# A change to a kernel

A Trainium2 kernel in raw Bass. Each change is traced through the code before it is run; then its result is given, and at the end why.

## The inputs

From the reference program:

~~~python
D_MODEL = 1024
BATCH = 1
SEQ = 512
DEPTH = 1
DEC_BATCH = 8
DEC_SEQ = 4
PAST_LEN = 4096
PAGE_SIZE = 128
S5_WIDTH = D_MODEL // 2
S5_GROUP = 16
S5_GROUPS = S5_WIDTH // S5_GROUP
S5_STATE = 64
RET_HEADS = 4
RET_DK = D_MODEL // 8
RET_DV = D_MODEL // 8
RET_WIDTH = RET_HEADS * RET_DV
RET_CHUNK = 128
MIX_WIDTH = S5_WIDTH + RET_WIDTH
IN_WIDTH = S5_WIDTH + RET_HEADS * (2 * RET_DK + 2 * RET_DV)
IN_SPLITS = (S5_WIDTH,
             S5_WIDTH + RET_HEADS * RET_DK,
             S5_WIDTH + 2 * RET_HEADS * RET_DK,
             S5_WIDTH + 2 * RET_HEADS * RET_DK + RET_WIDTH)
D_FF = ((8 * D_MODEL // 3 + 255) // 256) * 256
N_MOD = 9
ROPE_BASE = 10000.0
EPS = 1e-6
kernel_name = 'hymba_s5_retnet_macaron_adaln_step'
~~~

The reference program's inputs, by name, type and shape:

~~~text
x_prompt: float32 [1, 512, 1024]
x_sample: float32 [8, 4, 1024]
state_ssm_re: float32 [1, 8, 32, 64]
state_ssm_im: float32 [1, 8, 32, 64]
state_ret: float32 [1, 8, 4, 128, 128]
c_prompt: float32 [1, 1024]
c_sample: float32 [8, 1024]
w_ada: float32 [1, 1024, 9216]
b_ada: float32 [1, 9216]
norm_ffn1: float32 [1, 1024]
ffn1_w_in: float32 [1, 1024, 5632]
ffn1_w_out: float32 [1, 2816, 1024]
norm_mix: float32 [1, 1024]
w_in_mix: float32 [1, 1024, 2560]
s5_lambda_re: float32 [1, 32, 64]
s5_lambda_im: float32 [1, 32, 64]
s5_log_dt: float32 [1, 32]
s5_b_re: float32 [1, 32, 64, 16]
s5_b_im: float32 [1, 32, 64, 16]
s5_c_re: float32 [1, 32, 16, 64]
s5_c_im: float32 [1, 32, 16, 64]
s5_d: float32 [1, 512]
s5_w_glu: float32 [1, 512, 1024]
w_out_mix: float32 [1, 1024, 1024]
norm_ffn2: float32 [1, 1024]
ffn2_w_in: float32 [1, 1024, 5632]
ffn2_w_out: float32 [1, 2816, 1024]
w_ada_final: float32 [1024, 2048]
b_ada_final: float32 [2048]
norm_final: float32 [1024]
~~~

## The kernel

This version passes the check below. Parts that the changes do not touch are left out, as marked.

~~~python
from contextlib import ExitStack, contextmanager
import numpy as np
import concourse.bass as bass
from concourse import mybir
F32, F32R = mybir.dt.float32, mybir.dt.float32r
ALU, ACT = mybir.AluOpType, mybir.ActivationFunctionType
P = 128
D_MODEL, SEQ, DEC_BATCH, DEC_SEQ, PAST_LEN = 1024, 512, 8, 4, 4096
D_FF = ((8 * D_MODEL // 3 + 255) // 256) * 256
EPS = 1e-6
DT = D_MODEL // P
HALVES = 2
HP, HS = SEQ // 2, DEC_BATCH * DEC_SEQ // 2
HALF = HP + HS
NS = DEC_BATCH * DEC_SEQ
TOK = SEQ + NS
# ... lines 17 to 21 left out
CT, NT, SEG = 4, 16, 128
ADA_BLOCKS, ADA_UNITS, ADA_N = 22, 4, 512
MOD_TILES = ADA_BLOCKS * 4
SH1, SC1, G1, SH2, SC2, G2, SH3, SC3, G3, SHF, SCF = range(0, MOD_TILES, DT)
# ... lines 26 to 52 left out
class Steps:
    def __init__(self, eng, sem):
        self.eng, self.sem, self.base, self.k = eng, sem, 0, 0
# ... lines 56 to 60 left out
    def step(self, ins):
        self.mark(ins)
        self.wait()
    @contextmanager
    def loop(self, start, end, per):
        before = self.base + self.k
        with self.eng.Fori(start, end) as i:
            self.base, self.k = (i - start) * per + before, 0
            yield i
            assert self.k == per, (self.k, per)
        self.base, self.k = before + (end - start) * per, 0
def build(nc, a):
    with ExitStack() as ctx:
        def sb(name, shape, dt=F32):
            return ctx.enter_context(nc.sbuf_tensor(name, shape, dt))
        sems = {}
        def sem(name):
            if name not in sems:
                sems[name] = ctx.enter_context(nc.semaphore(name))
            return sems[name]
        x = sb("x", [P, DT, HALVES, HALF])
        h_hi = sb("h_hi", [P, DT, HALVES, HALF], F32R)
# ... lines 83 to 91 left out
        sumsq, root = (sb(n, [P, HALVES, HALF]) for n in ("sumsq", "root"))
        rms = sb("rms", [P, 6])
        hs32 = root[:].rearrange("p h n -> p (h n)")[:, 0:DT * NS].rearrange("p (t h n) -> p t h n", t=DT, h=HALVES)
        gs = [sb(f"gs{s}", [P, HALVES, HS]) for s in range(2)]
        tmp = [sb(f"tmp{s}", [P, HALVES, HALF]) for s in range(2)]
        h32 = [sb(f"h32_{s}", [P, HALVES, HALF]) for s in range(2)]
        s5r, s5lam, s5beta, s5pow = sb("s5r", [P, NT]), sb("s5lam", [P, 2, NT]), sb("s5beta", [P, 2, NT]), sb("s5pow", [P, 2, 8, NT])
        s5t = sb("s5t", [P, 8, NT])
# ... lines 100 to 114 left out
        proj = sb("proj", [P, 20, TOK])
        bus = sb("bus", [P, 2, NT, NS])
        norm_tmp, norm_out = (proj[:, n:n + DT].rearrange("p t (h c) -> p t h c", h=HALVES) for n in (DT, 0))
        sb("hid_rest", [P, 2 * HT * TOK - 20 * TOK - 2 * NT * NS])
        with ExitStack() as e_life:
            et = e_life.enter_context(nc.sbuf_tensor("et", [P, 2, NT, SEG], F32))
        with ExitStack() as late:
            def lsb(name, shape):
                return late.enter_context(nc.sbuf_tensor(name, shape, F32))
# ... lines 124 to 128 left out
        with ExitStack() as life:
            ada_raw = [life.enter_context(nc.sbuf_tensor(f"ada_raw{u}", [P, 2, ADA_N], F32)) for u in range(ADA_UNITS)]
            ada_hi = [life.enter_context(nc.sbuf_tensor(f"ada_hi{u}", [P, 2, ADA_N], F32R)) for u in range(2)]
            ada_lo = [life.enter_context(nc.sbuf_tensor(f"ada_lo{u}", [P, 2, ADA_N], F32R)) for u in range(2)]
        with ExitStack() as life:
            def rsb(name, shape):
                return life.enter_context(nc.sbuf_tensor(name, shape, F32))
# ... lines 136 to 141 left out
        with ExitStack() as life:
            def rsb(name, shape):
                return life.enter_context(nc.sbuf_tensor(name, shape, F32))
            ks = rsb("ks", [P, TOK])
            vt, kt = rsb("vt", [P, 5, DV]), rsb("kt", [P, 5, DK])
            sc = rsb("sc", [P, 10 * P])
            scs = rsb("scs", [NS, NS])
            hc = rsb("hc", [P, HC_N])
            s0, sn = rsb("s0", [P, DEC_BATCH, DV]), rsb("sn", [P, DEC_BATCH, DV])
            qm = rsb("qm", [P, DEC_BATCH, NS])
            on = rsb("on", [P, 5, DV])
# ... lines 153 to 158 stand in the diff
        acc = [ctx.enter_context(nc.psum_tensor(f"acc{s}", [P, 2, 512], F32)) for s in range(2)]
        pn = ctx.enter_context(nc.psum_tensor("pn", [P, 2, 512], F32))
        pa = ctx.enter_context(nc.psum_tensor("pa", [P, 512], F32))
        pt = ctx.enter_context(nc.psum_tensor("pt", [P, 512], F32))
        def prmv(name):
            return prm[:, PRM[name][0]:PRM[name][1]]
# ... lines 165 to 168 left out
        def prompt(t):
            return t[:, :, 0:HP]
        def sample(t):
            return t[:, :, HP:HALF]
# ... lines 173 to 183 left out
            return (acc[0][:, 0, 0:SEQ], acc[0][:, 1, 0:3 * P], acc[1][:, 0, 0:2 * P], acc[0][:, 1, 3 * P:4 * P])[t]
        raw_in = [sem(f"raw_in{s}") for s in range(2)]
        hi_ready = [sem(f"hi_ready{s}") for s in range(2)]
        lo_ready = [sem(f"lo_ready{s}") for s in range(2)]
# ... lines 188 to 199 stand in the diff
        h_hi_ready = [sem("h_hi_even"), sem("h_hi_odd")]
        h_lo_ready = [sem("h_lo_even"), sem("h_lo_odd")]
        hs_ready, hs_hi_ready, hs_lo_ready, scaled = sem("hs_ready"), sem("hs_hi_ready"), sem("hs_lo_ready"), sem("scaled")
        hid_hi_ready, hid_lo_ready = sem("hid_hi_ready"), sem("hid_lo_ready")
# ... lines 204 to 206 left out
        s5_angle, s5_exp, s5_trig, bbar_ready, bbar_turned, lb_ready = (sem(n) for n in (
            "s5_angle", "s5_exp", "s5_trig", "bbar_ready", "bbar_turned", "lb_ready"))
# ... lines 209 to 229 left out
        def _(sp):
            sp.dma_start(prm[:], a["prm"]).then_inc(prm_in, 16)
            def source(phase):
# ... lines 233 to 235 left out
                if name in ("up", "down"):
                    j = (UP if name == "up" else DOWN).index(phase)
                    return a[f"ffn{1 + j // 2}_{name}"], (j % 2) * n
                return a[name], 2 if phase == PROJ_REST else 0
            def load_unit(phase, i, s, first_use=False):
                src, off = source(phase)
                k = phase[2]
                if not first_use:
# ... lines 244 to 257 stand in the diff
            load_unit(UP[0], 0, 1, first_use=True)
            sp.dma_start(lc[:], a["s5_c"].rearrange("p (t r c) -> p t r c", t=NT, r=2)).then_inc(c_in, 16)
            def load_up(phase, block0, done=0):
                n_ada = 9 if block0 else 0
                if n_ada:
                    if done == 0:
                        load_unit(phase, 0, 0)
                    for u in range(ADA_UNITS):
                        load_ada(block0, u)
                    if done == 0:
                        load_unit(phase, 0, 1)
                    with sp.Fori(1, n_ada) as f:
                        load_unit(phase, f, 0)
                        for u in range(ADA_UNITS):
                            load_ada(f + block0, u)
                        load_unit(phase, f, 1)
                with sp.Fori(n_ada, HT) as f:
# ... lines 275 to 284 left out
            for r in range(2):
                sp.dma_start(flat(tmp[r])[:, 0:NT * 32], a["s5_b"][r]).then_inc(b_in, 16)
# ... lines 287 to 338 left out
        def _(pool):
            st = Steps(pool, pool_step)
            def tt(out, in0, in1, op, moving=False):
                if moving:
                    pool.sem_inc(pool_settled, 1)
                return pool.tensor_tensor(out, in0, in1, op)
            def split_lo(pair, s, k):
                pool.wait_ge(hi_ready[s], pair + 1)
                tt(w_lo[s][:, 0:k], w_raw[s][:, 0:k], w_hi[s][:, 0:k].bitcast(F32), ALU.subtract).then_inc(lo_ready[s], 1)
            def split_pairs(phase, start=0):
                first, n, k = phase
                with pool.Fori(start, n) as i:
                    split_lo(i + first, 0, k)
                    split_lo(i + first, 1, k)
            def norm_lo(j):
                for i in range(DT // 2):
                    pool.wait_ge(h_hi_ready[0], DT // 2 * j + i + 1)
                    tt(prompt(h_lo[:, 2 * i]), prompt(norm_out[:, 2 * i]), prompt(h_hi[:, 2 * i]).bitcast(F32), ALU.subtract)\
                        .then_inc(h_lo_ready[0], 1)
            def normed_phase(j, phase):
                split_lo(phase[0], 0, phase[2])
# ... lines 360 to 370 stand in the diff
            split_pairs(UP[1])
            split_pairs(DOWN[1])
            normed_phase(1, PROJ_U)
            pool.sem_inc(xi_ready, 2)
            def segment(ct, j):
                gi, b = 4 * ct + j, j % 2
                er, ei = et[:, 0, bass.ds(4 * ct, 4), :], et[:, 1, bass.ds(4 * ct, 4), :]
# ... lines 378 to 381 left out
                st.mark(tt(pa_, z[b][:, 0], ei, ALU.mult, moving=True))
                st.step(tt(pb_, z[b][:, 1], er, ALU.mult))
                tt(xc[b][:, 1], pa_, pb_, ALU.add).then_inc(xi_ready, 1)
            def rotate(m, swapped, ct, rotated):
                pool.wait_ge(swapped, ct + 1)
                tile = proj[:, m]
                st.mark(tt(tile, tile, rope[0], ALU.mult, moving=True))
                st.step(tt(swap[:], swap[:], rope[1], ALU.mult))
                tt(tile, tile, swap[:], ALU.add, moving=True).then_inc(rotated, 1)
# ... lines 391 to 414 left out
            def spread_v(h):
# ... lines 416 to 418 left out
                tt(vm[0:NS], vt[0:NS, 4, :].unsqueeze(1).broadcast_to([NS, DEC_BATCH, DV]),
                   hsv(h, "bmask")[0:NS].unsqueeze(2).broadcast_to([NS, DEC_BATCH, DV]), ALU.mult, moving=True).then_inc(vm_ready, 1)
            def head(h, split_g=False, last=False):
# ... lines 422 to 427 left out
                tt(h_lo[:, h + 4], tmp[1][:], h_hi[:, h + 4].bitcast(F32), ALU.subtract, moving=True).then_inc(r_lo_ready, 1)
                if split_g:
                    for m in (2 * h, 2 * h + 1):
                        pool.wait_ge(g_hi_ready, m + 1)
                        for n, part in ((HP, prompt), (HS, sample)):
                            at = 0 if part is prompt else SEQ
# ... lines 434 to 437 left out
            with st.loop(0, HEADS // 2, 1) as h:
                head(h, split_g=True)
            for h in range(HEADS // 2, HEADS):
                head(h, last=(h == HEADS - 1))
# ... lines 442 to 448 left out
        def _(act):
            st = Steps(act, act_step)
            def copy(out, in_, scale=1.0):
                return nc.scalar.activation(out, in_, ACT.Copy, scale=scale)
            def split_hi(pair, s, k, first_use=False):
                act.wait_ge(raw_in[s], 16 * pair + 16)
                if not first_use:
# ... lines 456 to 465 stand in the diff
                    act.wait_ge(ada_turned, b)
                copy(ada_row, pa[0:2 * NC_, :]).then_inc(ada_row_ready, 1)
            act.wait_ge(prm_in, 16)
            act_c = h32[0][:, 0, 0:DT * NC_]
# ... lines 470 to 501 stand in the diff
                return nc.scalar.activation(prompt(out), prompt(in_), ACT.Identity, bias=mod[:, m[1], 0:1], scale=mod[:, m[0], 0:1])
            def norm_hi(j, sc, sh):
# ... lines 504 to 516 stand in the diff
                first = phase[0]
                def hidden(f, ada, first_use=False, k_next=DT, split=False):
                    pair = f + first
                    b = f + block0
                    if not split:
                        split_hi(pair, 1, DT)
                    if ada:
                        ada_split(b, 0)
                        ada_split(b, 1)
                    act.wait_ge(acc_ready[0], pair + 1)
                    if not first_use:
                        act.wait_ge(acc_free[1], pair)
                    nc.scalar.activation(tmp[0][:], acc[0][:, :, 0:HALF], ACT.Silu).then_inc(acc_free[0], 1)
                    split_hi(pair + 1, 0, k_next)
                    if ada:
                        ada_split(b, 2)
                        ada_split(b, 3)
                    act.wait_ge(acc_free[1], pair + 1)
                    copy(hid_hi[:, f], h32[0][:]).then_inc(hid_hi_ready, 1)
                    if ada:
# ... lines 537 to 560 left out
            copy(lb[:], pn[:].rearrange("p r (t n) -> p t r n", t=CT)).then_inc(lb_ready, 1)
# ... lines 562 to 599 left out
            def read_bu(ct, j):
# ... lines 601 to 603 left out
                copy(bu[j % 2][:], pn[:].rearrange("p r (t n) -> p r t n", t=4)).then_inc(bu_ready, 1)
            def channel_tile(ct, k_next, first=False, last=False):
# ... lines 606 to 621 left out
                copy(lcs[:], lc[:, bass.ds(4 * ct, 4)]).then_inc(lcs_staged, 1)
# ... lines 623 to 647 left out
            def copy_vk(h):
                if not (isinstance(h, int) and h == 0):
                    act.wait_ge(scores_ready, h)
                copy(vs, proj[:, 4 * h + 6]).then_inc(vs_ready, 1)
                copy(ks[:], proj[:, 4 * h + 5]).then_inc(ks_ready, 1)
            def read_vt(h):
                act.wait_ge(tv_ready, h + 1)
                copy(vt[:, 0:4], acc[1][:, 1].rearrange("p (t n) -> p t n", t=4)).then_inc(vt_ready, 1)
            def gelu(m):
                nc.scalar.activation(proj[:, m], proj[:, m], ACT.Gelu_apprx_tanh).then_inc(gelu_ready, 1)
# ... lines 658 to 660 left out
                copy(sample(h_hi[:, m]), in_s).then_inc(g_hi_ready, 1)
            def head(h, vt_next=True, vk_next=True):
# ... lines 663 to 667 left out
                copy(h_hi[:, h + 4], tmp[1][:]).then_inc(r_hi_ready, 1)
# ... lines 669 to 679 left out
            def glu_tile(i, k_next):
# ... lines 681 to 685 left out
                nc.scalar.activation(tmp[0][:], acc[0][:, :, 0:HALF], ACT.Sigmoid).then_inc(acc_free[0], 1)
                split_hi(pair + 1, 0, k_next)
                act.wait_ge(acc_free[1], pair + 1)
                copy(glu_hi[:, i], h32[0][:]).then_inc(m_hi_ready, 1)
# ... lines 690 to 694 left out
            with act.Fori(1, OUT[1]) as i:
# ... lines 696 to 706 left out
            for i in range(DT // 2):
                odd = 2 * i + 1
                act.wait_ge(scaled, 5 * 3 + i + 2)
                odd_tile((odd + SCF, odd + SHF), x[:, odd], norm_tmp[:, odd]).then_inc(y_odd, 1)
        @block.vector
        def _(dve):
            st = Steps(dve, dve_step)
            v = nc.vector
# ... lines 715 to 721 stand in the diff
                   prmv("bias")[:, bass.ds(4 * b, 4)].unsqueeze(2).broadcast_to([P, 4, NC_]), ALU.add).then_inc(mod_ready, 1)
            def scale_mod(j, sc, blocks):
                dve.wait_ge(mod_ready, blocks)
                gain = prmv("gain")[:, DT * j:DT * j + DT].unsqueeze(2).broadcast_to([P, DT, NC_])
                st.step(v.scalar_tensor_tensor(out=mod[:, sc:sc + DT, :], in0=mod[:, sc:sc + DT, :], scalar=1.0, in1=gain,
                                               op0=ALU.add, op1=ALU.mult))
# ... lines 728 to 730 left out
            def norm_rstd(j):
# ... lines 732 to 734 left out
                ident = prmv("ident")
                v.scalar_tensor_tensor(out=view4(tmp[0]), in0=rms[:, 0:4].unsqueeze(2).broadcast_to([P, 4, P]), scalar=float(D_MODEL),
                                       in1=ident.unsqueeze(1).broadcast_to([P, 4, P]), op0=ALU.mult, op1=ALU.mult)
                v.scalar_tensor_tensor(out=tmp[1][0:HS, :, 0:HS], in0=rms[0:HS, 4:6].unsqueeze(2).broadcast_to([HS, 2, HS]),
# ... lines 739 to 741 left out
            def norm_samples(out, sc, sh):
                rs = pn[:, :, HP:HALF].unsqueeze(1).broadcast_to([P, DT, HALVES, HS])
                st.step(tt(out, x[:, :, :, HP:HALF], rs, ALU.mult))
                for n, op in ((sc, ALU.mult), (sh, ALU.add)):
                    for h in range(HALVES):
# ... lines 747 to 749 left out
                        if n == sc:
                            st.mark(ins)
                    if n == sc:
                        st.wait()
                return ins
            steps = ((0,), (1,), (2, 3), (4, 5), (6, 7))
            def scaled_tiles(tiles):
                lo, n = tiles[0], len(tiles)
                tt(norm_tmp[:, lo:lo + n, :, 0:HP], x[:, lo:lo + n, :, 0:HP],
                   pn[:, :, 0:HP].unsqueeze(1).broadcast_to([P, n, HALVES, HP]), ALU.mult).then_inc(scaled, 1)
# ... lines 760 to 774 stand in the diff
                        even_tile(j, m, norm_out[:, m], sc, sh).then_inc(tile_ready[0], 1)
                        if m:
                            odd_lo(m - 1)
                        else:
                            norm_samples(hs32, sc, sh).then_inc(hs_ready, 1)
                    else:
                        dve.wait_ge(hs_hi_ready, j + 1)
                        tt(h_lo[:, :, :, HP:HALF], hs32, h_hi[:, :, :, HP:HALF].bitcast(F32), ALU.subtract).then_inc(hs_lo_ready, 1)
                odd_lo(DT - 1)
            def up(phase, block0, before_last=None):
                first = phase[0]
                def hidden(f, ada, turned=None):
                    pair = f + first
                    b = f + block0
                    if ada:
                        ada_lo_split(b, 0)
                        ada_lo_split(b, 1)
                        if not (isinstance(f, int) and f == 0):
                            read_mod(b - 1)
                        ada_lo_split(b, 2)
                        ada_lo_split(b, 3)
# ... lines 796 to 799 left out
                    if not (isinstance(f, int) and f == 0):
                        dve.wait_ge(hid_lo_ready, f + HT * UP.index(phase))
                    tt(h32[0][:], tmp[0][:], acc[1][:, :, 0:HALF], ALU.mult).then_inc(acc_free[1], 1)
                    dve.wait_ge(acc_free[1], pair + 1)
                    dve.wait_ge(hid_hi_ready, f + (HT * UP.index(phase) + 1))
                    tt(hid_lo[:, f], h32[0][:], hid_hi[:, f].bitcast(F32), ALU.subtract).then_inc(hid_lo_ready, 1)
                if block0:
                    hidden(0, True)
                    with dve.Fori(1, 9) as f:
                        hidden(f, True)
                    hidden(9, False, turned=block0 + 8)
                    if before_last:
                        before_last()
                    hidden(10, False)
# ... lines 814 to 820 stand in the diff
                tt(gs[s][:].rearrange("p h (b s) -> p h b s", s=DEC_SEQ), sample4(acc[s]),
                   per_seq(mod[:, m + gate_, 1:NC_]), ALU.mult).then_inc(acc_free[s], 1)
                dve.wait_ge(acc_free[s], pair + 1)
# ... lines 824 to 839 stand in the diff
            tt(c_split[:, :, NC_:2 * NC_], h32[0][:, 0, 0:DT * NC_].rearrange("p (t n) -> p t n", n=NC_),
               c_split[:, :, 0:NC_].bitcast(F32), ALU.subtract).then_inc(c_ready, 1)
            ada_lo_split(0, 0)
            ada_lo_split(0, 1)
            lam = prmv("lam").rearrange("p (a t) -> p a t", a=3)
            dve.wait_ge(s5_exp, 1)
            st.mark(tt(s5t[:, 1], lam[:, 0], s5t[:, 0], ALU.mult))
            st.step(tt(s5t[:, 2], lam[:, 1], s5t[:, 0], ALU.mult))
            magic = 1.5 * 2.0 ** 23
            st.step(v.tensor_scalar(s5t[:, 4], s5t[:, 2], float(1 / (2 * np.pi)), magic, ALU.mult, ALU.add))
            st.step(v.tensor_scalar(s5t[:, 4], s5t[:, 4], magic, None, ALU.subtract))
            for part in TWO_PI:
                st.step(v.scalar_tensor_tensor(out=s5t[:, 2], in0=s5t[:, 4], scalar=-part, in1=s5t[:, 2],
                                               op0=ALU.mult, op1=ALU.add))
            st.step(v.tensor_scalar(s5t[:, 2], s5t[:, 2], PI_LOW, -PI_LOW, ALU.min, ALU.max))
            st.step(v.tensor_scalar(s5t[:, 5], s5t[:, 2], -1.0, None, ALU.mult))
            st.step(tt(s5t[:, 3], s5t[:, 2], s5t[:, 5], ALU.max))
# ... lines 857 to 874 stand in the diff
            pr, pi = s5pow[:, 0], s5pow[:, 1]
            t0, t1, t2, t3 = (s5t[:, n] for n in (4, 5, 6, 7))
            def unit_length(k):
                st.mark(tt(t0, pr[:, k], pr[:, k], ALU.mult))
                st.step(tt(t1, pi[:, k], pi[:, k], ALU.mult))
                st.step(tt(t0, t0, t1, ALU.add))
                st.step(v.tensor_scalar(t0, t0, -0.5, 1.5, ALU.mult, ALU.add))
                st.mark(tt(pr[:, k], pr[:, k], t0, ALU.mult))
                st.step(tt(pi[:, k], pi[:, k], t0, ALU.mult))
            def s5_constants():
                dve.wait_ge(s5_trig, 1)
                for k in range(8):
                    if k:
# ... lines 888 to 890 left out
                        st.mark(tt(pr[:, k], t0, t1, ALU.subtract))
                        st.step(v.tensor_scalar(pi[:, k], t2, 2.0, None, ALU.mult))
                    unit_length(k)
                st.mark(tt(s5lam[:, 0], s5r[:], pr[:, 0], ALU.mult))
                st.step(tt(s5lam[:, 1], s5r[:], pi[:, 0], ALU.mult))
                st.mark(tt(t0, lam[:, 0], lam[:, 0], ALU.mult))
                st.mark(tt(t1, lam[:, 1], lam[:, 1], ALU.mult))
                st.step(v.tensor_scalar(t2, s5lam[:, 0], 1.0, None, ALU.subtract))
                st.step(tt(t0, t0, t1, ALU.add))
                st.step(v.reciprocal(t3, t0))
                st.mark(tt(t0, t2, lam[:, 0], ALU.mult))
                st.step(tt(t1, s5lam[:, 1], lam[:, 1], ALU.mult))
                st.step(tt(t0, t0, t1, ALU.add))
                st.step(tt(s5beta[:, 0], t0, t3, ALU.mult))
                st.mark(tt(t0, s5lam[:, 1], lam[:, 0], ALU.mult))
# ... lines 906 to 912 stand in the diff
            def by_tile(t):
                return flat(t)[:, 0:NT * 32].rearrange("p (t c) -> p t c", t=NT)
            br, bi = by_tile(tmp[0]), by_tile(tmp[1])
            beta_r, beta_i = (s5beta[:, n].unsqueeze(2).broadcast_to([P, NT, 32]) for n in range(2))
            st.mark(tt(by_tile(h32[0]), br, beta_r, ALU.mult))
            st.step(tt(by_tile(root), bi, beta_i, ALU.mult))
            st.mark(tt(by_tile(h32[0]), by_tile(h32[0]), by_tile(root), ALU.subtract))
            st.mark(tt(by_tile(h32[1]), br, beta_i, ALU.mult))
            st.step(tt(by_tile(sumsq), bi, beta_r, ALU.mult))
            tt(by_tile(h32[1]), by_tile(h32[1]), by_tile(sumsq), ALU.add).then_inc(bbar_ready, 1)
            st.mark(v.memset(et[:, 0, :, 0:1], 1.0))
            st.step(v.memset(et[:, 1, :, 0:1], 0.0))
            def table(i):
                for k in range(7):
                    n = 2 ** k
                    er, ei = (et[:, r, bass.ds(4 * i, 4), 0:n] for r in range(2))
                    o_r, o_i = (et[:, r, bass.ds(4 * i, 4), n:2 * n] for r in range(2))
                    qr, qi = (s5pow[:, r, k, bass.ds(4 * i, 4)].unsqueeze(2).broadcast_to([P, 4, n]) for r in range(2))
                    u0, u1, u2, u3 = (view4(t)[:, :, 0:n] for t in (tmp[0], tmp[1], root, sumsq))
# ... lines 932 to 950 left out
            def read_y(ct, j):
                gi = 4 * ct + j
                dve.wait_ge(y_ready, gi + 3)
                v.scalar_tensor_tensor(out=proj[:, ct, SEG * j:SEG * (j + 1)], in0=proj[:, ct, SEG * j:SEG * (j + 1)],
                                       scalar=prm[:, bass.ds(ct + PRM["skip"][0], 1)], in1=pa[:, 0:SEG],
                                       op0=ALU.mult, op1=ALU.add).then_inc(y_used, 1)
            def segment(ct, j):
# ... lines 958 to 980 left out
                tt(xc[b][:, 0], u0, u1, ALU.subtract).then_inc(xr_ready, 1)
# ... lines 982 to 1011 left out
            def operands(h):
# ... lines 1013 to 1021 left out
                v.tensor_copy(vt[0:NS, 4], pn[0:NS, 1, DK:DK + DV]).then_inc(kt_ready, 1)
                dve.wait_ge(scores_ready, h + 1)
                at = 0
# ... lines 1025 to 1029 left out
            def head_normed(h):
                dve.wait_ge(spp_ready, h + 1)
                dve.wait_ge(head_stored, 32 * h + 16)
                v.tensor_copy(sp_out[:], pn[:, 0, 0:DV]).then_inc(sp_ready, 1)
                dve.wait_ge(o_ready, h + 1)
                for t in range(5):
                    rows = P if t < 4 else NS
# ... lines 1037 to 1044 left out
                v.scalar_tensor_tensor(out=sn[:].rearrange("p (c b) v -> p c (b v)", c=2),
                                       in0=s0[:].rearrange("p (c b) v -> p c (b v)", c=2), scalar=hsv(h, "g4"), in1=acc[0][:],
                                       op0=ALU.mult, op1=ALU.add).then_inc(sn_ready, 1)
                dve.wait_ge(hrstd_ready, h + 1)
                for t in range(5):
                    rows = P if t < 4 else NS
# ... lines 1051 to 1053 left out
            def gated(h):
# ... lines 1055 to 1058 left out
                tt(sample(tmp[1]), pn[:, 1, 2 * P:2 * P + NS].rearrange("p (h n) -> p h n", h=2),
                   proj[:, 4 * h + 7, SEQ:TOK].rearrange("p (h n) -> p h n", h=2), ALU.mult).then_inc(m32_ready, 1)
# ... lines 1061 to 1094 left out
            def glu_tile(i, first=False):
# ... lines 1096 to 1100 left out
                tt(h32[0][:], tmp[0][:], acc[1][:, :, 0:HALF], ALU.mult).then_inc(acc_free[1], 1)
                dve.wait_ge(acc_free[1], pair + 1)
                dve.wait_ge(m_hi_ready, i + 1)
                tt(glu_lo[:, i], h32[0][:], glu_hi[:, i].bitcast(F32), ALU.subtract).then_inc(m_lo_ready, 1)
# ... lines 1105 to 1121 left out
        def _(pe):
            mm = nc.tensor.matmul
# ... lines 1124 to 1155 left out
            def ada_unit(b, u):
                pe.wait_ge(ada_lo_ready, 4 * b + (u + 1))
# ... lines 1158 to 1164 left out
            def ada_turn(b):
                pe.wait_ge(ada_row_ready, b + 1)
                if not (isinstance(b, int) and b == 0):
                    pe.wait_ge(mod_ready, b)
                for t in range(4):
                    ins = mm(pt[:, NC_ * t:NC_ * (t + 1)], ada_row[:, P * t:P * (t + 1)], prmv("sel")[0:2 * NC_],
# ... lines 1171 to 1179 left out
                return lambda t: pe.wait_ge(sem_, base + t + 1)
            def mean_square(j):
                pe.wait_ge(sumsq_ready, j + 1)
                for h in range(HALVES):
# ... lines 1184 to 1191 stand in the diff
                    mm(pn[:, h, 0:HP], prmv("mean"), view4(tmp[0])[:, 2 * h:2 * h + 2], start=True, stop=True)
                    ins = mm(pn[:, h, HP:HALF], prmv("mean")[0:HS], tmp[1][0:HS, h, 0:HS], start=True, stop=True)
                ins.then_inc(rstd_ready, 1)
            def up(phase, block0, j=None):
                first, n, k = phase
                def hidden(f, ada, first_use=False, ready=None, turned=None):
                    if ready:
                        both_units(f + first, k, ready, first_use)
                    else:
                        unit(f + first, 0, k, h_hi, h_lo)
                    if ada:
                        if not (isinstance(f, int) and f == 0):
# ... lines 1204 to 1208 left out
                    if not ready:
                        unit(f + first, 1, k, h_hi, h_lo)
# ... lines 1211 to 1220 left out
                else:
                    hidden(0, False, ready=ready)
                    with pe.Fori(1, n) as f:
                        hidden(f, False)
            def down(phase):
# ... lines 1226 to 1228 left out
                with pe.Fori(1, n) as i:
# ... lines 1230 to 1235 left out
                ada_unit(0, u)
            def ada_block(b):
                ada_unit(b, 0)
                ada_unit(b, 1)
# ... lines 1240 to 1249 stand in the diff
            pe.wait_ge(bbar_ready, 1)
            for r in range(2):
                for t in range(CT):
                    ins = nc.tensor.transpose(pn[:, r, P * t:P * (t + 1)], flat(h32[r])[:, P * t:P * (t + 1)], prmv("ident"))
# ... lines 1254 to 1258 left out
            unit(PROJ_U[0] + 1, 0, DT, h_hi, h_lo)
            unit(PROJ_U[0] + 1, 1, DT, h_hi, h_lo)
            pe.sem_inc(y_ready, 2)
            def b_u(ct, j):
                pe.wait_ge(bu_ready, 4 * ct + (j + 1))
                for r in range(2):
                    for t in range(4):
                        ins = mm(pn[:, r, SEG * t:SEG * (t + 1)], lbs[:, r, t], proj[:, ct, SEG * j:SEG * (j + 1)],
# ... lines 1267 to 1322 left out
            def front(h):
# ... lines 1324 to 1326 left out
                nc.tensor.transpose(pn[0:NS, 1, DK:DK + DV], vs[:, SEQ:TOK], ident).then_inc(tv_ready, 1)
# ... lines 1328 to 1332 left out
                nc.tensor.transpose(pn[0:NS, 1, 0:DK], ks[:, SEQ:TOK], ident).then_inc(tk_ready, 1)
# ... lines 1334 to 1339 left out
            def middle(h):
# ... lines 1341 to 1351 left out
                for qt in range(4):
                    for t in range(qt + 1):
                        at = sum(SEQ - P * n for n in range(t)) + P * (qt - t)
                        mm(pt[:, DV * qt:DV * (qt + 1)], sc[:, at:at + P], vt[:, t], start=(t == 0), stop=(t == qt))
                mm(pa[0:NS, 0:DV], scs[:], vt[0:NS, 4], start=False, stop=True).then_inc(o_ready, 1)
# ... lines 1357 to 1361 left out
            def back(h, last=False):
# ... lines 1363 to 1367 left out
                nc.tensor.transpose(pn[:, 1, 2 * P:2 * P + NS], on[0:NS, 4], ident[0:NS, 0:NS]).then_inc(ot_ready, 1)
# ... lines 1369 to 1460 left out
    feeds["ada"] = tiled(wa, (4, 2, P), (ADA_BLOCKS, ADA_N), (3, 0, 2, 1, 4)).reshape(ADA_BLOCKS, 4, P, 2 * ADA_N)
# ... lines 1462 to 1501 left out
    sp = out["ssm_prompt"].reshape(P, 2, NT).transpose(1, 2, 0).reshape(2, 1, 1, 32, 64)
# ... lines 1503 to 1507 left out
~~~

## The check

Each version is built for the chip and then run in the instruction-level simulator with its race detector on. The run must end, and the outputs must be finite and agree with the reference within bounds. A version can fail by a data race, a semaphore race, a deadlock, NaN or inf, wrong values, a read of memory that it has not written, or a refusal by the build. The simulator fills memory that was never written with NaN and refuses most reads of bytes that still belong to an earlier tile.

## Change 1, to the kernel above

~~~diff
--- before.py
+++ after.py
@@ -153,6 +153,11 @@
             sp_out = rsb("sp_out", [P, DV])
             xs_last = rsb("xs_last", [P, 2, NT, DEC_BATCH])
         sb("ada_region", [P, 2 * ADA_UNITS * 2 * ADA_N])
+        def raw_of(b, u):
+            if isinstance(b, int) and b in (1, 2):
+                region = (et[:].rearrange("p r t n -> p (r t n)"), proj[:].rearrange("p t n -> p (t n)"))[b - 1]
+                return region[:, 2 * ADA_N * u:2 * ADA_N * (u + 1)].rearrange("p (k n) -> p k n", k=2)
+            return ada_raw[u][:]
         ada_row = h32[1][0:2 * NC_].rearrange("p h n -> p (h n)")[:, 0:ADA_N]
         rope = [t[:].rearrange("p h n -> p (h n)") for t in (sumsq, root)]
         vs = rope[0]
@@ -188,12 +193,18 @@
         acc_ready = [sem(f"acc_ready{s}") for s in range(2)]
         acc_free = [sem(f"acc_free{s}") for s in range(2)]
         ada_in = [sem(f"ada_in{u}") for u in range(ADA_UNITS)]
+        ada_early = [[sem(f"ada_early{b}_{u}") for u in range(ADA_UNITS)] for b in (1, 2)]
+        def ada_arrival(b, u):
+            if isinstance(b, int) and b in (1, 2):
+                return ada_early[b - 1][u], 16
+            return ada_in[u], 16 if isinstance(b, int) and b == 0 else 16 * b - 16
         ada_hi_ready, ada_lo_ready, ada_used = sem("ada_hi_ready"), sem("ada_lo_ready"), sem("ada_used")
         ada_row_ready, ada_turned, mod_ready = sem("ada_row_ready"), sem("ada_turned"), sem("mod_ready")
         prm_in, x_in, b_in, c_in = sem("prm_in"), sem("x_in"), sem("b_in"), sem("c_in")
         rope_in, h0_in, hc_in, s0_in, hsm_in = sem("rope_in"), sem("h0_in"), sem("hc_in"), sem("s0_in"), sem("hsm_in")
         silu_c, c_hi_ready, c_ready = sem("silu_c"), sem("c_hi_ready"), sem("c_ready")
         sumsq_ready, ms_ready, root_ready = sem("sumsq_ready"), sem("ms_ready"), sem("root_ready")
+        squares = sem("squares")
         scale1_ready = sem("scale1_ready")
         diag_ready, rstd_ready = sem("diag_ready"), sem("rstd_ready")
         tile_ready = [sem("tile_even"), sem("tile_odd")]
@@ -244,14 +255,16 @@
                     sp.wait_ge(lo_ready[s], phase[0] + i)
                 sp.dma_start(w_raw[s][:, 0:k, :],
                              src[i + off, s].rearrange("p (k m) -> p k m", k=k)).then_inc(raw_in[s], 16)
-            def load_ada(b, u, first_use=False):
-                if not first_use:
+            def load_ada(b, u):
+                if not isinstance(b, int) or b > 3:
                     sp.wait_ge(ada_lo_ready, (b - 1) * 4 + u + 1)
-                sp.dma_start(ada_raw[u][:], a["ada"][b, u].rearrange("p (k n) -> p k n", k=2)).then_inc(ada_in[u], 16)
+                elif b == 3:
+                    sp.wait_ge(ada_lo_ready, u + 1)
+                sp.dma_start(raw_of(b, u), a["ada"][b, u].rearrange("p (k n) -> p k n", k=2)).then_inc(ada_arrival(b, u)[0], 16)
             for u in range(ADA_UNITS):
-                load_ada(0, u, first_use=True)
+                load_ada(0, u)
             sp.dma_start(x[:], a["x"].rearrange("p (t h n) -> p t h n", t=DT, h=2)).then_inc(x_in, 16)
-            with sp.Fori(1, 4) as b:
+            for b in range(1, 4):
                 for u in range(ADA_UNITS):
                     load_ada(b, u)
             load_unit(UP[0], 0, 0, first_use=True)
@@ -360,11 +373,11 @@
                 split_lo(phase[0], 1, phase[2])
                 norm_lo(j)
                 split_pairs(phase, 1)
-            pool.wait_ge(x_in, 16)
-            st.step(pool.memset(sumsq[:], 0.0))
-            with st.loop(0, DT, 2) as m:
-                st.step(tt(root[:], x[:, m], x[:, m], ALU.mult, moving=True))
-                st.step(tt(sumsq[:], sumsq[:], root[:], ALU.add))
+            pool.wait_ge(squares, 2)
+            st.step(tt(sumsq[:], norm_tmp[:, 0], norm_tmp[:, 1], ALU.add))
+            for m in range(2, DT):
+                pool.wait_ge(squares, m + 1)
+                st.step(tt(sumsq[:], sumsq[:], norm_tmp[:, m], ALU.add))
             pool.sem_inc(sumsq_ready, 1)
             normed_phase(0, UP[0])
             split_pairs(DOWN[0])
@@ -456,10 +469,10 @@
                     act.wait_ge(acc_ready[s], pair)
                 copy(w_hi[s][:, 0:k], w_raw[s][:, 0:k]).then_inc(hi_ready[s], 1)
             def ada_split(b, u):
-                act.wait_ge(ada_in[u], 16 * b + 16)
+                act.wait_ge(*ada_arrival(b, u))
                 if not (isinstance(b, int) and b == 0 and u < 2):
                     act.wait_ge(ada_used, 4 * b + (u - 1))
-                copy(ada_hi[u % 2][:], ada_raw[u][:]).then_inc(ada_hi_ready, 1)
+                copy(ada_hi[u % 2][:], raw_of(b, u)).then_inc(ada_hi_ready, 1)
             def ada_read(b):
                 act.wait_ge(ada_used, 4 * b + 4)
                 if not (isinstance(b, int) and b == 0):
@@ -470,32 +483,36 @@
             nc.scalar.activation(act_c, prmv("c"), ACT.Silu).then_inc(silu_c, 1)
             act.wait_ge(silu_c, 1)
             copy(c_split[:, :, 0:NC_], act_c.rearrange("p (t n) -> p t n", n=NC_)).then_inc(c_hi_ready, 1)
-            for u in range(2):
-                ada_split(0, u)
             lam = prmv("lam").rearrange("p (a t) -> p a t", a=3)
-            nc.scalar.activation(s5t[:, 0], lam[:, 2], ACT.Exp).then_inc(s5_exp, 1)
-            for u in range(2, 4):
-                ada_split(0, u)
-            ada_read(0)
-            act.wait_ge(s5_angle, 1)
-            nc.scalar.activation(s5r[:], s5t[:, 1], ACT.Exp)
-            nc.scalar.activation(s5pow[:, 1, 0], s5t[:, 2], ACT.Sin)
-            nc.scalar.activation(s5pow[:, 0, 0], s5t[:, 3], ACT.Sin).then_inc(s5_trig, 1)
+            def s5_step_sizes():
+                nc.scalar.activation(s5t[:, 0], lam[:, 2], ACT.Exp).then_inc(s5_exp, 1)
+            def s5_trig_values():
+                act.wait_ge(s5_angle, 1)
+                nc.scalar.activation(s5r[:], s5t[:, 1], ACT.Exp)
+                nc.scalar.activation(s5pow[:, 1, 0], s5t[:, 2], ACT.Sin)
+                nc.scalar.activation(s5pow[:, 0, 0], s5t[:, 3], ACT.Sin).then_inc(s5_trig, 1)
             def norm_root(j):
                 if j == 0:
                     nc.scalar.activation(hrstd[:, 0], eps_t[:], ACT.Sqrt)
                 act.wait_ge(ms_ready, j + 1)
                 nc.scalar.activation(rms[:, 0:4], pn[:, 0, HALF:HALF + 4], ACT.Sqrt, bias=eps_t[:])
                 nc.scalar.activation(rms[0:HS, 4:6], pn[0:HS, 0, HALF + 4:HALF + 6], ACT.Sqrt, bias=eps_t[0:HS]).then_inc(root_ready, 1)
-            def ada_block(b):
-                for u in range(4):
+            for b in range(4):
+                for u in range(ADA_UNITS):
                     ada_split(b, u)
-                ada_read(b)
-            with act.Fori(1, 3) as b:
-                ada_block(b)
+                    if u == 0 and b:
+                        ada_read(b - 1)
+                    if (b, u) == (0, 1):
+                        s5_step_sizes()
+                if b == 0:
+                    s5_trig_values()
+                if b in (1, 2):
+                    act.wait_ge(x_in, 16)
+                    for m in range(4 * b - 4, 4 * b):
+                        nc.scalar.activation(norm_tmp[:, m], x[:, m], ACT.Square).then_inc(squares, 1)
             act.wait_ge(eps_ready, 1)
             norm_root(0)
-            ada_block(3)
+            ada_read(3)
             split_hi(UP[0][0], 0, DT, first_use=True)
             split_hi(UP[0][0], 1, DT, first_use=True)
             def odd_tile(m, out, in_):
@@ -504,13 +521,17 @@
                 for i in range(DT // 2):
                     done = DT // 2 * j + i + 1
                     even, odd = 2 * i, 2 * i + 1
+                    def even_hi():
+                        act.wait_ge(tile_ready[0], done)
+                        copy(prompt(h_hi[:, even]), prompt(norm_out[:, even])).then_inc(h_hi_ready[0], 1)
+                    if i == 0:
+                        even_hi()
+                        act.wait_ge(hs_ready, j + 1)
+                        copy(h_hi[:, :, :, HP:HALF], hs32).then_inc(hs_hi_ready, 1)
                     act.wait_ge(scaled, 5 * j + i + 2)
                     odd_tile((odd + sc, odd + sh), norm_out[:, odd], norm_tmp[:, odd]).then_inc(tile_ready[1], 1)
-                    act.wait_ge(tile_ready[0], done)
-                    copy(prompt(h_hi[:, even]), prompt(norm_out[:, even])).then_inc(h_hi_ready[0], 1)
-                    if i == 0:
-                        act.wait_ge(hs_ready, j + 1)
-                        copy(h_hi[:, :, :, HP:HALF], hs32).then_inc(hs_hi_ready, 1)
+                    if i:
+                        even_hi()
                     act.wait_ge(tile_ready[1], done)
                     copy(prompt(h_hi[:, odd]), prompt(norm_out[:, odd])).then_inc(h_hi_ready[1], 1)
             def up(phase, block0, normed=False):
@@ -715,7 +736,7 @@
             tt = v.tensor_tensor
             def ada_lo_split(b, u):
                 dve.wait_ge(ada_hi_ready, 4 * b + (u + 1))
-                tt(ada_lo[u % 2][:], ada_raw[u][:], ada_hi[u % 2][:].bitcast(F32), ALU.subtract).then_inc(ada_lo_ready, 1)
+                tt(ada_lo[u % 2][:], raw_of(b, u), ada_hi[u % 2][:].bitcast(F32), ALU.subtract).then_inc(ada_lo_ready, 1)
             def read_mod(b):
                 dve.wait_ge(ada_turned, b + 1)
                 tt(mod[:, bass.ds(4 * b, 4), :], pt[:, 0:4 * NC_].rearrange("p (t n) -> p t n", n=NC_),
@@ -760,15 +781,15 @@
             def even_tile(j, m, out, sc, sh):
                 dve.wait_ge(scaled, 5 * j + (1, 3, 4, 5)[m // 2])
                 return v.tensor_scalar(prompt(out), prompt(norm_tmp[:, m]), mod[:, m + sc, 0:1], mod[:, m + sh, 0:1], ALU.mult, ALU.add)
-            def norm(j, sc, sh, scaled_before=False):
+            def norm(j, sc, sh, scaled_before=0):
                 if not scaled_before:
                     norm_rstd(j)
                 def odd_lo(m):
                     dve.wait_ge(h_hi_ready[1], DT // 2 * j + m // 2 + 1)
                     tt(prompt(h_lo[:, m]), prompt(norm_out[:, m]), prompt(h_hi[:, m]).bitcast(F32), ALU.subtract)\
                         .then_inc(h_lo_ready[1], 1)
-                for tiles in steps:
-                    if not scaled_before:
+                for n, tiles in enumerate(steps):
+                    if n >= scaled_before:
                         scaled_tiles(tiles)
                     m = tiles[0]
                     if m % 2 == 0:
@@ -814,7 +835,7 @@
                 else:
                     with dve.Fori(0, HT) as f:
                         hidden(f, False)
-            def residual(pair, s, m, gate_, square):
+            def residual(pair, s, m, gate_, square, last=False):
                 dve.wait_ge(acc_ready[s], pair + 1)
                 st.mark(v.scalar_tensor_tensor(out=prompt(x[:, m]), in0=prompt(acc[s]), scalar=mod[:, m + gate_, 0:1],
                                                in1=prompt(x[:, m]), op0=ALU.mult, op1=ALU.add))
@@ -824,16 +845,20 @@
                 st.step(tt(sample(x[:, m]), sample(x[:, m]), gs[s][:], ALU.add))
                 if square:
                     st.step(tt(tmp[s][:], x[:, m], x[:, m], ALU.mult))
-                    st.step(tt(sumsq[:], sumsq[:], tmp[s][:], ALU.add))
+                    if not last:
+                        st.step(tt(sumsq[:], sumsq[:], tmp[s][:], ALU.add))
             def residuals(phase, gate_, square, extra=None, extra_steps=0):
                 if square:
                     st.step(v.memset(sumsq[:], 0.0))
-                with st.loop(0, 4, (8 if square else 4) + extra_steps) as i:
+                n = phase[1] - 1 if square else phase[1]
+                with st.loop(0, n, (8 if square else 4) + extra_steps) as i:
                     if extra:
                         extra(i)
                     for s in range(2):
                         residual(i + phase[0], s, 2 * i + s, gate_, square)
                 if square:
+                    for s in range(2):
+                        residual(n + phase[0], s, 2 * n + s, gate_, square, last=(s == 1))
                     dve.sem_inc(sumsq_ready, 1)
             v.memset(eps_t[:], EPS).then_inc(eps_ready, 1)
             dve.wait_ge(c_hi_ready, 1)
@@ -857,18 +882,13 @@
             v.tensor_scalar(s5t[:, 3], s5t[:, 3], -1.0, float(np.pi / 2), ALU.mult, ALU.add).then_inc(s5_angle, 1)
             ada_lo_split(0, 2)
             ada_lo_split(0, 3)
-            def ada_block(b):
-                ada_lo_split(b, 0)
-                ada_lo_split(b, 1)
+            for b in range(1, 4):
+                for u in range(ADA_UNITS):
+                    ada_lo_split(b, u)
                 read_mod(b - 1)
-                ada_lo_split(b, 2)
-                ada_lo_split(b, 3)
-            with dve.Fori(1, 3) as b:
-                ada_block(b)
             norm_rstd(0)
-            for tiles in steps:
+            for tiles in steps[:2]:
                 scaled_tiles(tiles)
-            ada_block(3)
             read_mod(3)
             scale_mod(0, SC1, 4)
             dve.sem_inc(scale1_ready, 1)
@@ -906,7 +926,7 @@
                 st.step(tt(t1, t2, lam[:, 1], ALU.mult))
                 st.step(tt(t0, t0, t1, ALU.subtract))
                 st.step(tt(s5beta[:, 1], t0, t3, ALU.mult))
-            norm(0, SC1, SH1, scaled_before=True)
+            norm(0, SC1, SH1, scaled_before=2)
             up(UP[0], 4, before_last=s5_constants)
             halve_gate(G1, 13)
             dve.wait_ge(b_in, 32)
@@ -1184,8 +1204,10 @@
                     for c in range(3):
                         cols = slice(P * c, min(P * (c + 1), HALF))
                         rows, at = (P, 2 * h + c) if c < 2 else (HS, 4 + h)
-                        ins = mm(pn[0:rows, 0, HALF + at:HALF + at + 1], sumsq[:, h, cols], prmv("mean")[:, 0:1],
-                                 start=True, stop=True)
+                        parts = [sumsq] if j == 0 else [sumsq, tmp[1]]
+                        for n, part in enumerate(parts):
+                            ins = mm(pn[0:rows, 0, HALF + at:HALF + at + 1], part[:, h, cols], prmv("mean")[:, 0:1],
+                                     start=(n == 0), stop=(n == len(parts) - 1))
                 ins.then_inc(ms_ready, 1)
                 pe.wait_ge(diag_ready, j + 1)
                 for h in range(HALVES):
@@ -1240,10 +1262,9 @@
                 ada_turn(b - 1)
                 ada_unit(b, 2)
                 ada_unit(b, 3)
-            with pe.Fori(1, 3) as b:
+            for b in range(1, 4):
                 ada_block(b)
             mean_square(0)
-            ada_block(3)
             ada_turn(3)
             up(UP[0], 4, j=0)
             down(DOWN[0])
~~~

### Trace

**1. Hunks in order.**
- `raw_of`: block 1 lands in `et`, block 2 in `proj`, the others in `ada_raw[u]`.
- Semaphores: eight `ada_early`, `ada_arrival`, `squares`.
- SP: blocks 1 to 3 become static; new waits.
- Pool: square-and-add loop replaced by adds of `norm_tmp` tiles.
- ACT: `ada_split` through the new helpers; startup reordered, `ada_read(b - 1)` after `ada_split(b, 0)`; squares into `norm_tmp`; `norm_hi` puts the even tile and samples first for i = 0.
- DVE: `norm(scaled_before=n)`; `residual(last)` leaves its square in `tmp[1]`; startup order.
- PE: `mean_square` accumulates `sumsq` and `tmp[1]` for j > 0; block 3 before `mean_square(0)`.

**2. Sizes of the new landing places.** `et` holds 2·16·128 = 4096 floats per partition; unit u takes 1024u to 1024u+1024, so u = 3 ends at 4096. `proj` holds 20·544 = 10880. Block 2 takes 0 to 4096. `norm_tmp` starts at tile 8, float 4352, so squares and block 2 do not meet. `norm_out` (0 to 4352) does overlap block 2.

**3. Does `et` share bytes with `ada_raw`?** `e_life` closes before `ada_raw` is allocated, and lines 124 to 128 are left out. However, `et` is read beside `z` and `xc` in the scan, and it is filled on DVE right after `up(UP[0], 4, ...)`, while blocks 13 to 21 still have to pass through `ada_raw`. A shared base would already ruin the passing version. Distinct bytes follow. `et` is first written otherwise by the `memset` after `bbar_ready`, far past block 1.

**4. Who overwrites block 2 in `norm_out`?** ACT's odd tiles and DVE's even tiles. DVE runs `read_mod(2)` after `ada_lo_split(2, 3)`, waiting for `ada_turned` 3, which PE issues in block 3 after units needing `ada_lo_ready` 12. Every later `scaled` or `tile_ready` increment is behind that. ACT's own reads precede `ada_hi_ready` 12. Ordered.

**5. Arrival counts.** `ada_in[u]`: b = 0 gives 16, b = 3 gives 32, b = 4 gives 48, symbolic b gives 16b−16. SP increments it for 0, 3, 4 and on, so the counts agree. Block 3 overwrites block 0 after `ada_lo_ready, u + 1`; block 4 waits 12+u+1, the split of block 3. Blocks 1 and 2 have one semaphore per transfer, and block 0's transfer on `ada_in[u]` has been consumed before block 3's is issued, so no two transfers in flight share a count.

**6. Startup deadlock?** ACT b = 0: splits 2 and 3 need `ada_used` 1 and 2, from PE after DVE's first two lows. `s5_exp` is issued after u = 1, so DVE reaches `s5_angle`, and ACT's wait after u = 3 ends.
- b = 1: `ada_split(1,0)` needs `ada_used` 3; `ada_read(0)` needs 4. PE `ada_turn(0)` needs `ada_row_ready` 1, already given. `ada_split(1,3)` needs 6, unit (1,1). DVE finishes four lows, then `read_mod(0)` needs `ada_turned` 1: given.
- b = 2: `ada_read(1)` needs `ada_used` 8 and `ada_turned` 1. `ada_turn(1)` needs `mod_ready` 1, given by `read_mod(0)`.
- b = 3: the same; `ada_split(3,3)` needs 14, unit (3,1).
- Then PE `mean_square(0)` needs `sumsq_ready` 1, from Pool after `squares` 8, issued by ACT after b = 2. `norm_root(0)` follows, DVE has passed `read_mod(2)`, then `ada_read(3)` gives `ada_row_ready` 4 for `ada_turn(3)`. No cycle.

**7. Is `pa` still protected?** Before, ACT read `pa` for b−1 before splitting (b, 0), so PE's unit (b, 0) was behind the read through `ada_hi_ready` and `ada_lo_ready`. Now the split comes first. `ada_lo_ready` 4b+1 can therefore be reached before `copy(ada_row, pa[0:2 * NC_, :])` is done. Protection needs a PE wait on `ada_row_ready` b inside `ada_unit`, at u = 0. Lines 1158 to 1164 are left out. The matmul loop has room there for such a wait, but nothing printed shows it. The PSUM page says a TensorE write and a ScalarE read of one bank collide, so without it this would be a race. Open.

**8. Pool.** `wait_ge(squares, 2)` covers tiles 0 and 1; m = 7 waits 8. ACT is the only incrementer, and the Trainium skill's PSUM page gives ScalarE a strict FIFO queue. Each add is stepped, so in-place `sumsq` is ordered. Operands are SBUF only, legal for GpSimd. The removed `moving=True` increments of `pool_settled` stood with loop-indexed addresses; no printed wait uses that semaphore. `root` is no longer scratch, so `hs32` has one hazard fewer.

**9. `norm_tmp` reuse.** `scaled_tiles` overwrites the squares after `norm_rstd(0)`, which reads `rms`; that is behind `ms_ready`, `sumsq_ready` and Pool's last stepped add. Its exact wait lines (732 to 734) are left out, unchanged.

**10. `norm` and `norm_hi`.** j = 0: two `scaled` increments beforehand, then n = 2, 3, 4 give 3, 4, 5; total 5 as the 5j formulas require. DVE n = 0: even tile 0, then `hs_ready`. ACT: `tile_ready[0]` 1, `hs_ready` 1, `hs_hi_ready`, `scaled` 2, odd tile 1, `h_hi_ready[1]` 1. DVE n = 1 waits `hs_hi_ready`: given. For j = 1, n = 1 scales before that wait, so ACT's `scaled` 7 arrives. n = 2: scaled 3, even tile 2, `odd_lo(1)`: given. Last, i = 3 waits `scaled` 5, issued at n = 4 before the final low. Clean. `pn` is read during these later scalings, while the first up phase's printed matmul work uses `acc`, `pa` and `pt`.

**11. `residuals`.** n = 3 for a square phase, 8 counts per trip: one mark and three steps for each s. The last pair is traced outside the loop, which `Steps` allows. `extra` is not called for the tail. The visible candidate is `table`, which uses `sumsq` as scratch (`u3`), so it cannot accompany a square phase; the calls themselves are left out.

**12. Is the last square intact for PE?** `residual(last=True)` steps `tmp[1]`, then `sumsq_ready` is incremented. DVE next writes `tmp[1]` in `norm_rstd`, from `rms`, after PE's matmuls and ACT's root. Shapes match: both [P, 2, 272].

**13. PSUM accumulation.** For each column n = 0 has `start=True`, n = 1 `start=False`. As the Trainium skill's PSUM page states, the start clears bits of the bank's quadrants, not data, and sets this column; the second matmul adds at once after it. Groups are not interleaved, so finished columns keep their data. Values come from the full sum of squares.

**14. Weighing.** No certain fault was found. The riskiest new access is PE's first write to `pa` in blocks 1 to 3 against ACT's delayed read; its closing line, if present, lies in the unseen part of `ada_unit`. The riskiest printed access, block 2 beneath `norm_out`, is closed by `read_mod(2)` waiting on `ada_turned`. The forecast is a pass, with a data race on `pa` as the main alternative.

Verdict before the run: it passes the check (chance of passing: 71 in 100).

### Result

The version passed the check.

## Why change 1 passed

A near version failed with a semaphore race:

~~~text
SemaphoreRace: Activation (I-1109) waits for semaphore $110 ada_in0 >= 16, which can be met by SP (I-53) (incremented it to 16) and also by SP (I-62) (incremented it to 48): on hardware the wait may pass after either.
~~~

From that version to this one:

~~~diff
--- before.py
+++ after.py
@@ -194,4 +194,9 @@
         acc_free = [sem(f"acc_free{s}") for s in range(2)]
         ada_in = [sem(f"ada_in{u}") for u in range(ADA_UNITS)]
+        ada_early = [[sem(f"ada_early{b}_{u}") for u in range(ADA_UNITS)] for b in (1, 2)]
+        def ada_arrival(b, u):
+            if isinstance(b, int) and b in (1, 2):
+                return ada_early[b - 1][u], 16
+            return ada_in[u], 16 if isinstance(b, int) and b == 0 else 16 * b - 16
         ada_hi_ready, ada_lo_ready, ada_used = sem("ada_hi_ready"), sem("ada_lo_ready"), sem("ada_used")
         ada_row_ready, ada_turned, mod_ready = sem("ada_row_ready"), sem("ada_turned"), sem("mod_ready")
@@ -256,5 +261,5 @@
                 elif b == 3:
                     sp.wait_ge(ada_lo_ready, u + 1)
-                sp.dma_start(raw_of(b, u), a["ada"][b, u].rearrange("p (k n) -> p k n", k=2)).then_inc(ada_in[u], 16)
+                sp.dma_start(raw_of(b, u), a["ada"][b, u].rearrange("p (k n) -> p k n", k=2)).then_inc(ada_arrival(b, u)[0], 16)
             for u in range(ADA_UNITS):
                 load_ada(0, u)
@@ -465,5 +470,5 @@
                 copy(w_hi[s][:, 0:k], w_raw[s][:, 0:k]).then_inc(hi_ready[s], 1)
             def ada_split(b, u):
-                act.wait_ge(ada_in[u], 16 * b + 16)
+                act.wait_ge(*ada_arrival(b, u))
                 if not (isinstance(b, int) and b == 0 and u < 2):
                     act.wait_ge(ada_used, 4 * b + (u - 1))
~~~

Block 0's wait could most easily have broken. The static SP loop lets blocks 1 and 2 be fetched without any `ada_lo_ready` wait, because they land in `et` and `proj`. Three transfers per unit can then be in flight together.

In the near version all of them ended in `.then_inc(ada_in[u], 16)`, and ACT waited `ada_in[u], 16 * b + 16`. The message names the wait `ada_in0 >= 16`, met by I-53 (to 16) and also by I-62 (to 48). A count of 48 is the third transfer on that semaphore, so I-62 is likely block 2, unit 0.

The rule comes from the message and the DMA page: transfers in flight on one semaphore can fill each other's count, so there should be one semaphore per in-flight slot. On a chip ACT could then copy stale words of block 0 (not run).

Here `return ada_early[b - 1][u], 16` gives blocks 1 and 2 their own semaphores. `ada_in[u]` then carries blocks 0, 3, 4 and on, at 16, 32, 48. Block 3 is issued only after `sp.wait_ge(ada_lo_ready, u + 1)`, which follows ACT's block 0 wait. Block 4 waits 12 + u + 1, the split of block 3. No two increments of one `ada_in[u]` are outstanding together.

The trace in hindsight. The forecast was right. Step 5 decided it: separate arrival semaphores, and block 0 consumed before block 3 is issued.

Step 4 is loose where it says "units needing `ada_lo_ready` 12": unit (2, 3) waits for 12, while units (3, 0) and (3, 1), which also stand before `ada_turn(2)`, wait for 13 and 14. The ordering holds either way.

Step 3 rested on left-out allocation lines and inferred "Distinct bytes follow". The lines where step 7's wait on `pa` would stand were left out, as were step 9's lines in `norm_rstd` and step 11's calls. In the simulator the pass settles step 7's open doubt and step 3's overlap; no run on a chip is shown. The passing version therefore shows no `pa` race under the checker.

To carry over. When a change lets more DMAs run ahead by giving them new landing buffers, and the consumer waits for them one at a time, check that each transfer in flight also has its own completion semaphore, or that a wait on the earlier transfer's completion or on its consumer stands before the later issue.
